# A change to a kernel

A Trainium2 kernel in Tile. Each change is traced through the code before it is run; then its result is given, and at the end why.

## The inputs

From the reference program:

~~~python
D_MODEL = 1024
BATCH = 1
SEQ = 256
DEPTH = 1
MLA_HEADS = 8
MLA_NOPE_DIM = 64
MLA_ROPE_DIM = 32
MLA_V_DIM = 64
MLA_Q_RANK = 256
MLA_KV_RANK = 128
MLA_WIDTH = MLA_HEADS * MLA_V_DIM
MOBA_HEADS = 8
MOBA_HEAD_DIM = 64
MOBA_WIDTH = MOBA_HEADS * MOBA_HEAD_DIM
MOBA_BLOCK = 256
MOBA_TOPK = 3
MOBA_Q_CHUNK = 16
ATTN_Q_BLOCK = 128
ROPE_THETA = 10000.0
EPS = 1e-6
N_BRANCHES = 2
IN_SIZES = (MLA_Q_RANK, MLA_KV_RANK, MLA_ROPE_DIM, MLA_WIDTH,
            MOBA_WIDTH, MOBA_WIDTH, MOBA_WIDTH, MOBA_WIDTH, N_BRANCHES * D_MODEL)
D_IN = MLA_Q_RANK + MLA_KV_RANK + MLA_ROPE_DIM + MLA_WIDTH + 4 * MOBA_WIDTH + N_BRANCHES * D_MODEL
DEPTH_2 = 2
N_MIXERS = 2
N_NSA_LAYERS = (DEPTH_2 + 1) // 2
N_DIFF_LAYERS = DEPTH_2 // 2
HEAD_DIM = 64
ROPE_DIM = HEAD_DIM // 4
ROPE_THETA_2 = 500000.0
NSA_HEADS = D_MODEL // HEAD_DIM
NSA_GROUPS = 4
NSA_HPG = NSA_HEADS // NSA_GROUPS
CMP_BLOCK = 32
CMP_STRIDE = 16
CMP_HIDDEN = 2 * HEAD_DIM
SEL_BLOCK = 64
SEL_TOPK = 16
def setup_inputs(seed=0):
    out = dict(first_inputs(seed))
    for name, value in second_inputs(seed + 1).items():
        if name != "x":
            out[name + "_2"] = value
    return out
def setup_inputs(seed=0):
    import zlib
    import numpy as np
    out = dict(_drawn_inputs(seed))
    spreads = {}
    factors = {'b_ada': 4.206,
     'g_post': 3.764,
     'g_q_lat': 8.0,
     'g_kv_lat': 4.502,
     'b_merge': 8.0,
     'ln_mix_g_2': 8.0,
     'ln_mlp_g_2': 2.907,
     'b_ada_2': 2.736,
     'nsa_b_gate_2': 8.0,
     'nsa_q_gain_2': 8.0,
     'nsa_k_gain_2': 8.0,
     'nsa_pe_k_2': 8.0,
     'nsa_pe_v_2': 3.619,
     'diff_q_gain_2': 8.0,
     'diff_k_gain_2': 8.0,
     'diff_lk1_2': 3.637,
     'diff_lq2_2': 8.0,
     'diff_lk2_2': 8.0,
     'diff_subln_g_2': 173.413}
    for name, (base, spread) in spreads.items():
        noise = np.random.default_rng([zlib.crc32(name.encode()), seed]).standard_normal(out[name].shape)
        drawn = base * np.exp(spread * noise) if base else spread * noise
        out[name] = __import__('jax').numpy.asarray(drawn.astype(out[name].dtype))
    for name, factor in factors.items():
        out[name] = (out[name] * factor).astype(out[name].dtype)
    return out
~~~

## The kernel

This version passes the check below. Parts that the changes do not touch are left out, as marked.

~~~python
import heapq
import math
from contextlib import ExitStack
import numpy as np
import concourse.bass as bass
import concourse.tile as tile
from concourse import mybir
from concourse._compat import with_exitstack
F32 = mybir.dt.float32
F32R = mybir.dt.float32r
BF16 = mybir.dt.bfloat16
I32 = mybir.dt.int32
# ... lines 13 to 16 left out
P = 128
# ... lines 18 to 46 left out
class Net:
    def __init__(self, ctx, tc, a, out):
# ... lines 49 to 59 left out
        self.tmp = pool("tmp", 6)
        self.gro = pool("gro", NGRO)
        self.small = pool("small", 4)
        self.ps = pool("ps", 2, space=PSUM)
# ... lines 64 to 67 left out
    def nm(self, s):
        self.names += 1
        return f"{s}_{self.names}"
    def bank(self, tag):
        return self.ps.tile([P, 512], F32, tag=tag, name=self.nm("ps" + tag))
    def t(self, pool, shape, dt, tag):
        return pool.tile(shape, dt, tag=tag, name=self.nm(tag))
    def tk(self):
        return self.t(self.tmp, [P, 512], F32, "tk")
    def small_(self, n, tag):
        return self.t(self.small, [P, n], F32, tag)
    def mm(self, out, lhsT, rhs, start, stop):
        n = 1
        for d in rhs.shape[1:]:
            n *= d
        if rhs.dtype == F32R:
            self.T += max(0.107, n * 0.000422)
        elif rhs.dtype == BF16:
            self.T += max(0.056, n * 0.000422)
        else:
            self.T += max(0.214, n * 0.00167)
        return self.nc.tensor.matmul(out, lhsT, rhs, start=start, stop=stop)
# ... lines 90 to 95 left out
    def step(self):
        due, _, gen = heapq.heappop(self.heap)
# ... lines 98 to 132 left out
        for it in items:
# ... lines 134 to 154 left out
    def split_hi(self):
# ... lines 156 to 161 left out
        if get is None:
            hi = self.t(self.wsp, [P, 2, 512], F32R, "wh")
            lo = self.t(self.wsp, [P, 2, 512], F32R, "wl")
        else:
            hi, lo = get[1]()
        self.nc.scalar.copy(hi[:, :, :n], r[:, :, :n])
        self.half = (r, hi, lo, n)
    def split_lo(self, later=False):
        r, hi, lo, n = self.half
        fs = [lambda k=k: self.nc.vector.tensor_tensor(out=lo[:, k, :n], in0=r[:, k, :n],
                                                       in1=hi[:, k, :n].bitcast(F32), op=ALU.subtract)
              for k in range(2)]
        self.split[self.n_split] = (hi, lo)
        self.n_split += 1
        if later:
            return fs
        for f in fs:
            f()
    def lend(self, key, j, name, get):
        self.lent[self.sub_of[key, j]] = (name, get)
    def room(self, i, keep):
        where = lambda k: self.lent[k][0] if k in self.lent else None
        w = where(i)
        n = sum(where(k) == w for k in range(keep, i + 1))
        return n <= (NSUB if w is None else self.cap.get(w, 1))
    def take(self, s, keep):
        while self.n_split <= min(s + self.look, len(self.subs) - 1) and self.room(self.n_split, keep):
            self.split_sub()
        return self.split[s]
    def plan_ada(self, parts):
        self.ada_steps = [(p, k) for p in parts for k in range(KT)]
        self.n_ada = 0
        self.n_ada_dma = 0
        self.ada_raw = {}
        self.ada_acc = None
        self.ada_open = False
        self.ada_done = set()
    def ada_step(self):
        (name, w, ccol, c0, fin), k = self.ada_steps[self.n_ada]
        while self.n_ada_dma < min(self.n_ada + NADA, len(self.ada_steps)):
            p, kd = self.ada_steps[self.n_ada_dma]
            r = self.t(self.adar, [P, 1024], F32, "adar")
            self.nc.sync.dma_start(out=r, in_=p[1][kd * P:(kd + 1) * P, p[3]:p[3] + 1024])
            self.ada_raw[self.n_ada_dma] = r
            self.n_ada_dma += 1
        r = self.ada_raw.pop(self.n_ada)
        v = self.nc.vector
        if k == 0:
            self.ada_acc = self.t(self.accp, [P, 1024], F32, "acc")
            ins = v.tensor_scalar(out=self.ada_acc, in0=r, scalar1=ccol[:, 0:1], scalar2=None, op0=ALU.mult)
            if self.n_ada == 0:
                self.tc.keep_in_program_order(ins)
        else:
            v.scalar_tensor_tensor(out=self.ada_acc, in0=r, scalar=ccol[:, k:k + 1], in1=self.ada_acc,
                                   op0=ALU.mult, op1=ALU.add)
        self.n_ada += 1
        if k == KT - 1:
            self.ada_open = True
            def finish(acc):
                if "G" in name:
                    yield from self.hold_for(lambda: self.n_grow < NGRO, 1.0)
                fin(acc)
                self.ada_done.add(name)
                self.ada_open = False
            self.spawn(finish(self.ada_acc), 2.5)
    def ada_proc(self):
        while self.n_ada < len(self.ada_steps):
            yield from self.hold_for(lambda: not self.ada_open, 0.5)
            self.ada_step()
            yield ADA_US[self.phase]
    def ada_need(self, name):
        self.until(lambda: name in self.ada_done)
    def cols_from_acc(self, acc):
        r = self.small_(8, "colsum")
        for g in range(2):
            ps = self.bank("C")
            for i in range(4):
                self.tr(ps[:, i * P:(i + 1) * P], acc[:, (4 * g + i) * P:(4 * g + i + 1) * P])
            self.nc.vector.tensor_reduce(out=r[:, 4 * g:4 * g + 4], in_=ps.rearrange("p (n k) -> p n k", k=P),
                                         axis=AX.X, op=ALU.add)
# ... lines 242 to 249 stand in the diff
        r = out if out is not None else self.small_(16, "rstd")[:, :n]
        p = m.shape[0]
        self.nc.gpsimd.tensor_tensor(out=r[:p], in0=m, in1=self.mhalf[:p, :n], op=ALU.pow)
        return r
    def rstd(self, ss, n, width):
        m = self.small_(16, "rstm")[:, :n]
        p = ss.shape[0]
        self.nc.vector.tensor_scalar(out=m[:p], in0=ss, scalar1=1.0 / width, scalar2=EPS,
                                     op0=ALU.mult, op1=ALU.add)
        return self.pow_half(m[:p], n)
    def sq_half(self, src, ss):
        self.nc.scalar.activation(out=self.tk(), in_=src, func=AF.Square, scale=1.0 / 32, accum_out=ss)
    def rstd2(self, ss):
        m = self.small_(1, "rstm1")
        self.nc.vector.tensor_scalar(out=m, in0=ss[:, 0:1], scalar1=ss[:, 1:2], scalar2=EPS, op0=ALU.add, op1=ALU.add)
        return self.pow_half(m, 1, self.small_(1, "rstd1"))
    def xn_halves(self, t, r):
        x0, x1 = self.tk(), self.tk()
        self.nc.vector.tensor_scalar(out=x0, in0=self.x[:, t, 0:512], scalar1=r[:, 0:1], scalar2=None, op0=ALU.mult)
        self.nc.scalar.activation(out=x1, in_=self.x[:, t, 512:1024], func=AF.Copy, scale=r[:, 0:1])
        return x0, x1
    def new_h(self, t):
        return (self.t(self.hT, [P, KT, P], F32R, f"hTh{t}"), self.t(self.hT, [P, KT, P], F32R, f"hTl{t}"))
    def h_half(self, xg, hl, g, ab):
        nc = self.nc
        hi, lo = hl
        ps = self.bank("C")
        for i in range(4):
            self.tr(ps[:, i * P:(i + 1) * P], xg[:, i * P:(i + 1) * P])
        full = self.tk().rearrange("p (k n) -> p k n", k=4)
        for i in range(4):
            k = 4 * g + i
            if g == 1:
                nc.scalar.activation(out=full[:, i], in_=ps[:, i * P:(i + 1) * P], func=AF.Identity,
                                     scale=ab[:, 1, k:k + 1], bias=ab[:, 0, k:k + 1])
            else:
                nc.vector.tensor_scalar(out=full[:, i], in0=ps[:, i * P:(i + 1) * P], scalar1=ab[:, 1, k:k + 1],
                                        scalar2=ab[:, 0, k:k + 1], op0=ALU.mult, op1=ALU.add)
        if g == 1:
            nc.vector.tensor_copy(hi[:, 4:8], full)
        else:
            nc.scalar.copy(hi[:, 0:4], full)
        nc.vector.tensor_tensor(out=lo[:, 4 * g:4 * g + 4], in0=full,
                                in1=hi[:, 4 * g:4 * g + 4].bitcast(F32), op=ALU.subtract)
    def h_proc(self, t, ss, name, acts):
        xn = self.xn_halves(t, self.rstd2(ss))
        yield L_NORM
        yield from self.hold_for(lambda: name + "1" in self.ada_done)
        hl = self.new_h(t)
        for g in range(2):
            self.h_half(xn[g], hl, g, self.ab[name])
        yield L_H
        for g in range(2):
            for k in range(4 * g, 4 * g + 4):
                acts[t][k] = (hl[0][:, k], hl[1][:, k])
            yield 0.5
    def act_T(self, src, hi, lo, scale=None, col=None):
        nc = self.nc
        ps = self.bank("C")
        for i in range(4):
            self.tr(ps[:, i * P:(i + 1) * P], src[:, i * P:(i + 1) * P])
        psv = ps.rearrange("p (k n) -> p k n", k=4)
        sc = col if col is not None else scale
        if sc is None:
            nc.scalar.copy(hi, psv)
            nc.vector.tensor_tensor(out=lo, in0=psv, in1=hi.bitcast(F32), op=ALU.subtract)
        else:
            nc.scalar.activation(out=hi, in_=psv, func=AF.Copy, scale=sc)
            nc.vector.scalar_tensor_tensor(out=lo.rearrange("p k n -> p (k n)"), in0=ps, scalar=sc,
                                           in1=hi.bitcast(F32).rearrange("p k n -> p (k n)"),
                                           op0=ALU.mult, op1=ALU.subtract)
    def turn(self, src, dst, k0, scale=None, col=None):
        hi = self.t(self.uT, [P, 4, P], F32R, "uTh")
        lo = self.t(self.uT, [P, 4, P], F32R, "uTl")
        self.act_T(src, hi, lo, scale, col)
        yield L_TURN
        for k in range(4):
            dst[k0 + k] = (hi[:, k], lo[:, k])
    def prods(self, t, bank, acts, n, key, pairs, nk, keep=None, k0=0, fin=None):
        al = acts[t]
        for j in pairs:
            s = self.sub_of[key, j]
            k = k0 + 2 * j
            self.until(lambda: al[k] is not None and al[k + 1] is not None)
            wh, wl = self.take(s, s if keep is None else keep)
            for i in range(2):
                (xh, xl), h, l = al[k + i], wh[:, i, :n], wl[:, i, :n]
                self.mm(bank[:, :n], xh, h, k + i == 0, False)
                self.mm(bank[:, :n], xh, l, False, False)
                self.mm(bank[:, :n], xl, h, False, k + i == nk - 1)
            if fin is not None and j == pairs[-1]:
                fin(t, bank[:, :n])
            self.pump()
    def chunk(self, key, acts, n, evac, tag="B"):
        nk = len(acts[0])
        pairs = list(range(nk // 2))
        for t in range(2):
            self.prods(t, self.bank(tag), acts, n, key, pairs, nk, self.sub_of[key, 0] if t == 0 else None, fin=evac)
    def chunk2(self, ka, na, eva, kb, nb, evb, acts, held=6):
        keep = self.sub_of[ka, 0]
        bs = {}
        m = held - 4
        lo, hi, al = list(range(m)), list(range(m, 4)), [0, 1, 2, 3]
        for t in range(2):
            self.prods(t, self.bank("B"), acts, na, ka, al, 8, keep if t == 0 else None, fin=eva)
            bs[t] = self.bank("S")
            self.prods(t, bs[t], acts, nb, kb, lo, 8, keep if t == 0 else None, fin=None if hi else evb)
        for t in range(2):
            if hi:
                self.prods(t, bs[t], acts, nb, kb, hi, 8, self.sub_of[kb, m] if t == 0 else None, fin=evb)
    def out_proj(self, key, acts, fin, held=6):
        b0 = [self.bank("B") for _ in range(2)]
        k0, k1 = key + "0", key + "1"
        m = 8 - held
        if m:
            for t in range(2):
                self.prods(t, b0[t], acts, 512, k0, list(range(m)), 8, self.sub_of[k0, 0] if t == 0 else None)
        keep = self.sub_of[k0, m]
        for t in range(2):
            kp = keep if t == 0 else None
            self.prods(t, b0[t], acts, 512, k0, list(range(m, 4)), 8, kp, fin=lambda t, b: fin(t, 0, b))
            self.prods(t, self.bank("O"), acts, 512, k1, [0, 1, 2, 3], 8, kp, fin=lambda t, b: fin(t, 1, b))
    def residual(self, name, nxt, acts, last=False):
        nc = self.nc
        v = nc.vector
        ss = {}
        def f(t, n, ps):
            o = slice(512 * n, 512 * n + 512)
            self.ada_need(name)
            tt = self.tk()
            v.tensor_tensor(out=tt, in0=ps, in1=self.grow[name][:, o], op=ALU.mult)
            self.add_x(t, n, tt, ss, nxt, acts, last)
            if t == 1 and n == 1:
                self.n_grow -= 1
        return f
    def add_x(self, t, n, tt, ss, nxt, acts, last=False):
        o = slice(512 * n, 512 * n + 512)
        xs = self.x[:, t, o]
        self.nc.vector.tensor_tensor(out=xs, in0=xs, in1=tt, op=ALU.add)
        if last:
            self.nc.sync.dma_start(out=self.out[0].rearrange("(t p) d -> p t d", p=P)[:, t, o], in_=xs)
            return
        if n == 0:
            ss[t] = self.small_(2, "ssx")
        self.sq_half(xs, ss[t][:, n:n + 1])
        if n == 1:
            self.spawn(self.h_proc(t, ss[t], nxt, acts))
    @staticmethod
    def empty(k):
        return [[None] * k for _ in range(2)]
    def setup(self):
        nc, a = self.nc, self.a
        c = self.const
        sync, gp = nc.sync, nc.gpsimd
        self.x = self.t(self.act, [P, 2, D], F32, "x")
# ... lines 405 to 412 stand in the diff
        gp.iota(jp, pattern=[[1, P]], base=0, channel_multiplier=-1)
        self.ident = self.t(c, [P, P], F32, "ident")
        nc.vector.tensor_scalar(out=self.ident, in0=jp, scalar1=0.0, scalar2=None, op0=ALU.is_equal)
        self.identb = self.t(c, [P, P], BF16, "identb")
        nc.vector.tensor_copy(self.identb, self.ident)
        self.maskb2 = self.t(c, [P, 2, P], BF16, "maskb2")
        self.maskb = self.maskb2[:, 0]
        nc.vector.tensor_scalar(out=self.maskb, in0=jp, scalar1=0.0, scalar2=NEG, op0=ALU.is_gt, op1=ALU.mult)
        nc.vector.tensor_copy(self.maskb2[:, 1], self.maskb)
        self.cdup = self.t(c, [P, 8, 2], F32, "cdup")
        self.zerob = self.t(c, [P, 8], BF16, "zerob")
        nc.vector.memset(self.zerob, 0.0)
        self.early = {("vmb", t): self.bank("O") for t in range(2)}
        scratch = self.early["vmb", 1][:, 0:256].rearrange("p (a b) -> p a b", a=2)
        for _ in range(8):
            self.mm(scratch, self.identb, self.maskb2, True, True)
        ps = self.bank("C")
        self.tr(ps[:, 0:32], crow, self.ident[0:32, 0:32])
        self.T = 4.0
        self.cs = self.t(c, [P, 16], F32, "cs")
        self.silu(self.cs[:, 0:8], ps[:, 0:8])
        self.cols1 = self.t(c, [P, 24], F32, "cols1")
        nc.vector.tensor_copy(self.cols1, ps[:, 8:32])
    def mid_setup(self):
        self.nc.vector.tensor_copy(self.cdup, self.cs[:, 0:8, None].to_broadcast([P, 8, 2]))
        nc, a = self.nc, self.a
        c = self.const
        gp = nc.gpsimd
        rows = self.t(self.setp, [P, P], F32, "rows")
        rows2 = self.t(self.setp, [P, P], F32, "rows2")
        gp.memset(rows, 0.0)
        gp.memset(rows2, 0.0)
        self.pos_i = self.t(self.rotp, [P, 2], I32, "posi")
        self.rows, self.rows2 = rows, rows2
        inv = self.inv = self.t(self.rotp, [P, 40], F32, "inv")
        for i in range(32):
            gp.memset(inv[:, i:i + 1], float(INV1[i]))
        for i in range(8):
            gp.memset(inv[:, 32 + i:33 + i], float(INV2[i]))
        def ld(dst, r0, src, n):
            nc.gpsimd.dma_start(out=dst[r0:r0 + n, :], in_=src.rearrange("(r p) -> r p", p=P))
        self.posi2 = self.t(self.rotp, [P, 2], I32, "posi2")
        for dst, src in ((self.pos_i, "positions"), (self.posi2, "positions_2")):
            nc.gpsimd.dma_start(out=dst, in_=a[src].rearrange("b (t p) -> p (b t)", p=P),
                                allow_slow_non_contiguous=True)
        ld(rows, 8, a["c_2"][0], 8)
        ld(rows, 24, a["ln_mix_g_2"].rearrange("l d -> (l d)"), 16)
        ld(rows, 40, a["ln_mlp_g_2"].rearrange("l d -> (l d)"), 16)
        ld(rows, 56, a["g_q_lat"][0], 2)
        ld(rows, 58, a["g_kv_lat"][0], 1)
        ld(rows, 59, a["diff_subln_g_2"][0], 1)
        for r0, n, src in ((60, 1, a["nsa_q_gain_2"]), (61, 3, a["nsa_k_gain_2"][0]), (64, 1, a["diff_q_gain_2"]),
                           (65, 1, a["diff_k_gain_2"])):
            for h in range(2):
                nc.gpsimd.dma_start(out=rows[r0:r0 + n, 64 * h:64 * h + 64], in_=src)
        ld(rows, 66, a["nsa_pe_k_2"][0].rearrange("l d -> (l d)"), 16)
        ld(rows, 82, a["nsa_pe_v_2"][0].rearrange("l d -> (l d)"), 16)
        for i in range(2):
            ld(rows2, 16 + 32 * i, a["b_ada_2"][i][0:2048], 16)
            ld(rows2, 32 + 32 * i, a["b_ada_2"][i][3072:5120], 16)
        gr = self.gr = self.t(self.rotp, [P, 5, 16], F32, "grow16")
        for i, src in enumerate((a["nsa_q_gain_2"][0], a["nsa_k_gain_2"][0, 1], a["nsa_k_gain_2"][0, 2],
                                 a["diff_q_gain_2"][0], a["diff_k_gain_2"][0])):
            nc.gpsimd.dma_start(out=gr[:, i], in_=bass.AP(tensor=src.tensor, offset=src.offset, ap=[[0, P], [1, 16]]))
    def silu(self, dst, src):
        th = self.t(self.setp, [P, 8], F32, "silu_t")
        self.nc.scalar.activation(out=th, in_=src, func=AF.Tanh, scale=0.5)
        self.nc.vector.tensor_scalar(out=th, in0=th, scalar1=0.5, scalar2=0.5, op0=ALU.mult, op1=ALU.add)
        self.nc.vector.tensor_tensor(out=dst, in0=th, in1=src, op=ALU.mult)
    def late_setup(self):
        nc, a = self.nc, self.a
        c = self.const
        v, gp = nc.vector, nc.gpsimd
        ps = self.bank("C")
        self.tr(ps[:, 0:P], self.rows)
        self.tr(ps[:, P:2 * P], self.rows2)
        self.cols = self.t(c, [P, 2, P], F32, "cols")
        v.tensor_copy(self.cols, ps[:, 0:2 * P].rearrange("p (a b) -> p a b", a=2))
        self.silu(self.cs[:, 8:16], self.cols[:, 0, 8:16])
        self.gq_cmp = self.t(c, [P, 1], F32, "gqcmp")
# ... lines 493 to 503 left out
    def rotary(self):
        nc, c, v = self.nc, self.const, self.nc.vector
        inv = self.inv
        tmp = self.tk()[:, 0:480].rearrange("p (i a b) -> p i a b", i=6, a=2)
# ... lines 508 to 511 left out
        ang = tmp[:, 0]
# ... lines 513 to 517 left out
        k = tmp[:, 1]
        v.tensor_scalar(out=k, in0=ang, scalar1=1.0 / TWO_PI, scalar2=MAGIC, op0=ALU.mult, op1=ALU.add)
        v.tensor_scalar(out=k, in0=k, scalar1=MAGIC, scalar2=None, op0=ALU.subtract)
# ... lines 521 to 525 left out
        sn = tmp[:, 2]
        hs = tmp[:, 3]
        nc.scalar.activation(out=sn, in_=ang, func=AF.Sin)
        nc.scalar.activation(out=hs, in_=ang, func=AF.Sin, scale=0.5)
        cs = tmp[:, 4]
        v.tensor_tensor(out=cs, in0=hs, in1=hs, op=ALU.mult)
        v.tensor_scalar(out=cs, in0=cs, scalar1=-2.0, scalar2=1.0, op0=ALU.mult, op1=ALU.add)
        ns = tmp[:, 5]
# ... lines 534 to 559 left out
    def plan(self):
# ... lines 561 to 614 left out
        def fin_cols(name, scale, bcols, gcols):
            def f(acc):
# ... lines 617 to 619 left out
                v.tensor_tensor(out=ab, in0=self.cols_from_acc(acc), in1=bcols(), op=ALU.add)
# ... lines 621 to 623 left out
        def fin_row(name, brow):
            def f(acc):
                g = self.t(self.gro, [P, 1024], F32, "grow")
                self.bcast_row(g, brow, 1024)
                self.row_from_acc(acc, g)
# ... lines 629 to 656 left out
    def start(self):
# ... lines 658 to 670 left out
        def advance():
            while loads:
# ... lines 673 to 677 left out
                else:
                    if len(units) >= used[0] + 8:
                        return
                    _, g, j = it
# ... lines 682 to 700 left out
        def warm(n):
            for _ in range(n):
                self.mm(scratch, self.identb, self.maskb2, True, True)
        def sums(g, los=()):
            los = list(los)
            acc = self.t(sp, [P, 512], F32, "acc0")
            accv = acc.rearrange("p (s n) -> p s n", s=2)
# ... lines 708 to 721 left out
            return acc
# ... lines 723 to 728 left out
        def pe_rows(g, acc):
            ps = self.bank("C")
            self.mm(ps[:, 0:8], self.identb, self.zerob, True, False)
            for k in range(2 * N_DVE[g], 8):
                u = units["u", g, k // 2][:, k % 2]
                for n in range(4):
                    self.mm(ps[:, 2 * n:2 * n + 2], u[:, n // 2, (n % 2) * P:(n % 2 + 1) * P], self.cdup[:, k],
# ... lines 736 to 741 left out
            for n in range(4):
                self.mm(ps[:, 2 * n:2 * n + 2], acc[:, n * P:(n + 1) * P], self.ones[:, 0:2], False, n == 3)
# ... lines 744 to 746 left out
        def h_pair(g, ps, tp):
# ... lines 748 to 754 left out
            full = self.tk().rearrange("p (i t n) -> p i t n", i=2, t=2)
# ... lines 756 to 759 left out
            la = nc.scalar.copy(hl[0][0][:, kk], full[:, :, 0])
            self.split_lo()
            v.tensor_copy(hl[1][0][:, kk], full[:, :, 1])
            for t in range(2):
                lv = v.tensor_tensor(out=hl[t][1][:, kk], in0=full[:, :, t], in1=hl[t][0][:, kk].bitcast(F32),
                                     op=ALU.subtract)
# ... lines 766 to 771 left out
            for _ in range(2):
# ... lines 773 to 785 left out
        acc = sums(0)
        warm(WARM[1])
        los = h_pair(0, pe_rows(0, acc), tp)
        for g in range(3):
            acc = sums(g + 1, los)
# ... lines 791 to 793 left out
            ps = pe_rows(g + 1, acc)
# ... lines 795 to 830 left out
    def soft(self, ps, segs, sums, pool):
# ... lines 832 to 841 left out
        p = self.tk() if pool is None else self.t(pool, [P, 512], F32, "P")
# ... lines 843 to 845 left out
    def trans_p(self, p, n, pool):
# ... lines 847 to 850 left out
        self.nc.scalar.copy(pt[:, 0:n * P], c[:, 0:n * P])
        return pt
    def causal(self, ps, c0):
        self.mm(ps[:, c0:c0 + P], self.identb, self.maskb, False, True)
    def causal2(self, out):
        self.mm(out, self.identb, self.maskb2, False, True)
    def heads_attention(self, pool, qk, v, sums, obanks, ready, done):
        items = []
        for h in range(8):
            st = {}
            def s1(h=h, st=st):
                q, k = qk(h)
                ps = self.bank("S")
                self.mm(ps[:, 0:P], q[:, 0:P], k[:, 0:P], True, False)
                self.causal(ps, 0)
                self.mm(ps[:, P:3 * P], q[:, P:2 * P], k[:, 0:2 * P], True, False)
# ... lines 867 to 870 left out
            def s3(h=h, st=st):
# ... lines 872 to 875 left out
                self.mm(obanks[0][:, o], pt[:, 0:P], v[0][:, o], True, True)
                self.mm(obanks[1][:, o], pt[:, P:2 * P], v[0][:, o], True, False)
                self.mm(obanks[1][:, o], pt[:, 2 * P:3 * P], v[1][:, o], False, True)
# ... lines 879 to 882 left out
    def gate_out(self, obanks, sums, sz, dst):
        v = self.nc.vector
        for t in range(2):
            r = self.small_(16, "rsum")
            v.reciprocal(r[:, 0:8], sums[:, t])
            o = self.tk()
# ... lines 889 to 893 left out
    def block1(self, acts):
        nc, a = self.nc, self.a
        v = nc.vector
        with self.tc.tile_pool(name="b1", bufs=1, reuse_waits="tile") as pool, \
                self.tc.tile_pool(name="b1p", bufs=2, reuse_waits="tile") as pp:
# ... lines 899 to 909 left out
            def rope(dst, src, t, nh, half, tc_, ts_, view, sview=None):
                sview = sview or view
                tmp = self.t(pp, [P, 512], F32, "rt")
                tv = tmp[:, 0:nh * 2 * half].rearrange("p (h s d) -> p h s d", s=2, d=half)
# ... lines 914 to 921 left out
            def ev_lat(t, ps):
                ss = self.small_(2, "sslat")
                tok = self.tk()
# ... lines 925 to 930 left out
                nc.scalar.copy(kr[:, 64:96], ps[:, 384:416])
# ... lines 932 to 935 left out
            def k_rope(t, kr):
# ... lines 937 to 941 left out
                nc.scalar.copy(kT[64:96, :, t * P:(t + 1) * P], c[64:96, None, 0:P].to_broadcast([32, 8, P]))
# ... lines 943 to 954 left out
            def up_q(t, g):
                c = self.bank("C")
                for k in range(2):
                    self.mm(c[:, :384], latT[:, k, t * P:(t + 1) * P], wuq[:, k, 384 * g:384 * g + 384], k == 0, k == 1)
                q = self.tk()
# ... lines 960 to 969 left out
                nc.scalar.copy(qT[0:96, 4 * g:4 * g + 4, t * P:(t + 1) * P],
# ... lines 971 to 973 left out
            def up_k(g):
                c = self.bank("C")
                for i in range(2):
                    self.mm(c[0:64, i * 256:(i + 1) * 256], kv[:, 2 * g + i, 0], latT[:, 2], True, True)
                nc.scalar.copy(kT[0:64, 2 * g:2 * g + 2], c[0:64].rearrange("p (h n) -> p h n", h=2))
                yield 1.2
                flags.add(("k", g))
            def up_v(t):
                c = self.bank("C")
                self.mm(c.rearrange("p (h d) -> p h d", d=64), latT[:, 2, t * P:(t + 1) * P], kv[:, :, 1], True, True)
                nc.scalar.copy(vm[t], c)
# ... lines 985 to 1011 left out
            def ev_v(t, ps):
                nc.scalar.copy(vb[t], ps)
# ... lines 1014 to 1018 left out
            def ev_rope(i, scale):
                def f(t, ps):
                    tok = self.t(pp, [P, 512], F32, "ropeo")
                    nc.scalar.copy(tok, ps)
# ... lines 1023 to 1092 left out
            def ev_ob(n):
                def f(t, ps):
# ... lines 1095 to 1098 left out
                    def fin():
                        hi, lo = yh[t][0][:, 4 * n:4 * n + 4], yh[t][1][:, 4 * n:4 * n + 4]
                        self.act_T(m[:, t, o], hi, lo, scale=0.5)
                        yield L_TURN
                        for k in range(4):
                            ya[t][4 * n + k] = (hi[:, k], lo[:, k])
# ... lines 1105 to 1117 left out
            def fin_y(t, n, ps):
# ... lines 1119 to 1122 left out
                if n == 1:
                    r = self.rstd2(ssy[t])
                    for i in range(2):
                        tt = self.tk()
# ... lines 1127 to 1136 left out
    def head_norm(self, ps, nh, dst, twice=False):
# ... lines 1138 to 1141 left out
        nc.scalar.copy(dv[:, :, 0], ps.rearrange("p (h d) -> p h d", d=64))
        sq = self.tk()
# ... lines 1144 to 1150 left out
    def part_rope(self, pp, x, nh, gi, t):
        v = self.nc.vector
        xv = x.rearrange("p (h d) -> p h d", d=64)
        tmp = pp.tile([P, 8, 16], F32, tag="prt", name=self.nm("prt"), bufs=2)
        for s in range(2):
            v.tensor_tensor(out=tmp[:, :nh, 8 * s:8 * s + 8], in0=xv[:, :, 8 - 8 * s:16 - 8 * s],
# ... lines 1157 to 1159 left out
        v.tensor_tensor(out=xv[:, :, 0:16], in0=xv[:, :, 0:16], in1=tmp[:, :nh], op=ALU.add)
    def nsa(self, acts):
        nc, a = self.nc, self.a
        v, gp = nc.vector, nc.gpsimd
        with self.tc.tile_pool(name="ns", bufs=1, reuse_waits="tile") as pool, \
                self.tc.tile_pool(name="nsp", bufs=3, reuse_waits="tile") as pp:
# ... lines 1166 to 1208 left out
            def ev_c(t, ps):
                nc.scalar.copy(kc[t], ps)
                if t == 1:
                    self.spawn(compress(), 1.2)
            def compress():
                consts()
                for i in range(2):
# ... lines 1216 to 1219 left out
                    for t in range(2):
# ... lines 1221 to 1223 left out
                        for h in range(2):
                            src = c[64 * h:64 * h + 64, 0:256].rearrange("p (g n) -> p g n", g=2)
                            eng = (nc.scalar.copy, v.tensor_copy)[h]
# ... lines 1227 to 1234 left out
                    for j in range(16):
                        self.mm(c[:, 0:80].rearrange("p (g n) -> p g n", n=16), w1[:, j], R[:, :, 2 * j:2 * j + 241:16],
# ... lines 1237 to 1247 left out
                    self.mm(c2[0:64, 0:64], hk, ck2[:, i], True, True)
# ... lines 1249 to 1262 left out
                    else:
# ... lines 1264 to 1266 left out
                        for g in range(2):
                            self.mm(c3[:, 64 * g:64 * g + 64], sel[:, g], kc_, True, True)
# ... lines 1269 to 1275 left out
            def ev_kv(i):
                def f(t, ps):
                    nc.scalar.copy(vs[t][:, i], ps[:, 256:512])
# ... lines 1279 to 1281 left out
                    def fin():
# ... lines 1283 to 1287 left out
                        hi, lo = kTh[:, :, i, P * t:P * t + P], kTl[:, :, i, P * t:P * t + P]
                        nc.scalar.activation(out=hi, in_=src, func=AF.Copy, scale=gcol)
                        v.scalar_tensor_tensor(out=lo, in0=src, scalar=gcol, in1=hi.bitcast(F32),
                                               op0=ALU.mult, op1=ALU.subtract)
# ... lines 1292 to 1300 left out
            def put_q(t, ps, G, p0, nh, name):
# ... lines 1302 to 1309 left out
                def g():
# ... lines 1311 to 1318 left out
                    for e in range(2):
# ... lines 1320 to 1323 left out
                        v.scalar_tensor_tensor(out=dst[b], in0=src[a], scalar=gcol, in1=dst[a].bitcast(F32),
                                               op0=ALU.mult, op1=ALU.subtract)
# ... lines 1326 to 1340 left out
            def cmp_item(G, t):
                st = {}
                def s1():
                    ps = self.bank("S")
                    for j in range(4):
                        self.mm(ps[:, 32 * j:32 * j + 32], qc[G, t][:, j], Kbd[:, 2 * G + j // 2],
                                True, True)
                    s = self.tk()[:, 0:P].rearrange("p (h n) -> p h n", n=16)
# ... lines 1349 to 1352 left out
                    v.tensor_tensor(out=s, in0=s, in1=m[:, :, None].to_broadcast([P, 8, 16]), op=ALU.subtract)
# ... lines 1354 to 1363 left out
                def s3():
                    self.mm(ob[G, t], st["pt"][:, 0:P], got["V"][:, G], False, True)
                    finish(G, t)
                return s1, s2, s3
            def finish(G, t):
                o = self.tk()
                nc.scalar.copy(o, ob[G, t])
                self.spawn(self.turn(o, oT[t], 4 * G), 1.2)
                flags.add(f"o{G}{t}")
            def att_items(G, t):
# ... lines 1374 to 1378 left out
                for gi, hs in enumerate(groups):
                    st = {}
                    def s1(hs=hs, st=st):
# ... lines 1382 to 1385 left out
                        for i, h in enumerate(hs):
                            sc = ps[:, 256 * i:256 * i + 2 * w].rearrange("p (b n) -> p b n", b=2)
                            q = qr[G, t][:, (h % 8) // 2, h % 2]
                            self.mm(sc, q, kTh[:, h // 4, :, 0:w], True, False)
                            self.mm(sc, q, kTl[:, h // 4, :, 0:w], False, False)
# ... lines 1391 to 1405 left out
                    def s3(hs=hs, st=st, gi=gi):
                        pt = st["pt"]
                        if gi == 0:
                            ob[G, t] = self.bank("O")
                            self.mm(ob[G, t], self.identb, self.zerob[:, None, :].to_broadcast([P, 64, 8]), True, False)
                        for i, h in enumerate(hs):
                            o = ob[G, t][:, 64 * (h % 8):64 * (h % 8) + 64]
                            gsl = slice(64 * (h // 4), 64 * (h // 4) + 64)
                            for b in range(2):
                                for kk in range(t + 1):
                                    c = (2 * i + b) * (t + 1) + kk
                                    self.mm(o, pt[:, c * P:(c + 1) * P], vs[kk][:, b, gsl], False, False)
# ... lines 1418 to 1442 left out
    def mlp(self, i, acts, nxt_name):
# ... lines 1444 to 1446 left out
        def ev_in(p):
            def f(t, ps):
                r = self.tk()
# ... lines 1450 to 1454 left out
        with self.tc.tile_pool(name="mw", bufs=MLP_RING, reuse_waits="tile") as pool:
# ... lines 1456 to 1463 left out
            y = [[self.bank(g) for g in ("O", "S")] for _ in range(2)]
# ... lines 1465 to 1481 left out
    def diff(self, acts):
        nc, a = self.nc, self.a
        v = nc.vector
        with self.tc.tile_pool(name="df", bufs=1, reuse_waits="tile") as pool, \
                self.tc.tile_pool(name="dfp", bufs=4, reuse_waits="tile") as pp:
# ... lines 1487 to 1490 left out
            def lam():
# ... lines 1492 to 1497 left out
                v.tensor_tensor(out=nlam, in0=ls[:, 1:2], in1=ls[:, 0:1], op=ALU.subtract)
# ... lines 1499 to 1523 left out
            def ev_v(hf):
                def f(t, ps):
                    nc.scalar.copy(dv[hf][t], ps)
# ... lines 1527 to 1530 left out
            def fin_t(hf, t):
                o = obs[hf, t]
                sq = self.tk()
# ... lines 1534 to 1537 left out
                ot = self.tk()
# ... lines 1539 to 1541 left out
            def item(hf, t, hs, last):
# ... lines 1543 to 1546 left out
                def s1():
                    pcs = []
                    sums = self.t(pool, [P, 2, 4], F32, f"dsum{hf}{t}{hs[0]}")[:, :, 0:nh]
                    for c in range(2):
                        ps = self.bank("S")
                        for i, h in enumerate(hs):
                            self.mm(ps[:, i * n:(i + 1) * n], qT[hf][64 * c:64 * c + 64, h, P * t:P * t + P],
# ... lines 1554 to 1570 left out
                def s3():
# ... lines 1572 to 1574 left out
                    for i, h in enumerate(hs):
                        o = slice(P * h, P * h + P)
                        for kk in range(t + 1):
                            c = (t + 1) * i + kk
                            self.mm(obs[hf, t][:, o], pt[:, c * P:(c + 1) * P], dv[hf][kk][:, o], kk == 0, kk == t)
# ... lines 1580 to 1625 left out
    for i, (shape, dtype) in enumerate(_OUTS):
# ... lines 1627 to 1633 left out
~~~

## The check

Each version is built for the chip and then run in the instruction-level simulator with its race detector on. The run must end, and the outputs must be finite and agree with the reference within bounds. A version can fail by a data race, a semaphore race, a deadlock, NaN or inf, wrong values, a read of memory that it has not written, or a refusal by the build. The simulator fills memory that was never written with NaN and refuses most reads of bytes that still belong to an earlier tile. Tile gives a tile its slot at its first write; tiles of one tag take their slots in the order in which the code first writes them, while other ready work may be reordered; a deadlock over slots is found when the kernel is built.

## Change 1, to the kernel above

~~~diff
--- before.py
+++ after.py
@@ -242,8 +242,13 @@
         return r
     def row_from_acc(self, acc, dst):
         for n in range(2):
+            a = acc[:, n * 512:(n + 1) * 512]
+            hi, lo = (self.t(self.tmp, [P, 512], F32R, "tk") for _ in range(2))
+            self.nc.scalar.copy(hi, a)
+            self.nc.vector.tensor_tensor(out=lo, in0=a, in1=hi.bitcast(F32), op=ALU.subtract)
             ps = self.bank("C")
-            self.mm(ps, self.ones, acc[:, n * 512:(n + 1) * 512], True, True)
+            self.mm(ps, self.onesr, hi, True, False)
+            self.mm(ps, self.onesr, lo, False, True)
             self.nc.vector.tensor_tensor(out=dst[:, n * 512:(n + 1) * 512], in0=ps,
                                          in1=dst[:, n * 512:(n + 1) * 512], op=ALU.add)
     def pow_half(self, m, n, out=None):
@@ -405,8 +410,9 @@
         crow = self.t(self.setp, [32, P], F32, "crow")
         for r0, n, src in ((0, 8, a["c"][0]), (8, 8, a["g_pre"][0]), (16, 16, a["b_ada"][0][0:2048])):
             sync.dma_start(out=crow[r0:r0 + n], in_=src.rearrange("(r p) -> r p", p=P))
-        self.ones = self.t(c, [P, P], F32, "ones")
-        nc.vector.memset(self.ones, 1.0)
+        self.onesr = self.t(c, [P, P], F32R, "ones")
+        nc.vector.memset(self.onesr, 1.0)
+        self.ones = self.onesr.bitcast(F32)
         self.mhalf = self.t(c, [P, 16], F32, "mhalf")
         nc.vector.memset(self.mhalf, -0.5)
         jp = self.t(self.setp, [P, P], I32, "jp")
~~~

### Trace

1. The hunks in order:
- `row_from_acc`: each of two trips now takes two `tk` tiles (`tmp`, F32R, [128, 512]) named `hi` and `lo`, adds a ScalarE copy and a VectorE subtract, and replaces one F32 matmul into a `C` bank by two F32R matmuls.
- `setup`: the constant with tag "ones" becomes F32R under `self.onesr`; `self.ones` becomes its F32 bitcast. Shape and bytes are unchanged.

2. Names and the first write. `self.onesr` is written by `nc.vector.memset(self.onesr, 1.0)` in `setup`, on the whole 128x128 tile. `pe_rows` still reads `self.ones[:, 0:2]` beside an F32 `acc`, so that matmul sees two F32 operands. The bitcast keeps the same tile, and `act_T` already applies `hi.bitcast(F32)` to whole tiles coming from `turn`. No unwritten byte is read.

3. Is a memset to F32R legal? The element is four bytes and the destination is SBUF; 1.0 is exact at any reduced mantissa. Printed lines write F32R from ScalarE copies, VectorE `tensor_copy` and `tensor_tensor`, but no printed line memsets F32R. The Trainium skill does not say whether this dtype is accepted by memset. This stays a residual build risk, with no refusal shown.

4. Arithmetic, trip n=0: `a = acc[:, 0:512]`, `hi` is its F32R rounding, and `lo = a - hi` is written in F32R. Both matmuls use lhsT [128,128] of ones and rhs [128,512], giving [128,512] column sums on every partition. The sum of `hi` and `lo` restores almost all of `a`. Trip n=1, the last, takes columns 512:1024. Both operands are F32R, so there is no mixed dtype. The values hold.

5. PSUM. `[P, 512]` F32 is 2048 bytes, one bank. The first matmul has start True and covers all 128 partitions and 512 columns; the second has start False and stop True, so it accumulates where the first set the bits. The Trainium skill's PSUM page states that `first_mm` clears the bank's bits over the written quadrants and that a later matmul without it adds where they are set. No other group is opened on `ps` between them. The VectorE add reads `ps` after both, by Tile's dependency. The accumulation closes here.

6. Slots of `tk`: `tmp` has 6. At n=0 `hi` and `lo` take two; at n=1 two more. The readers of `hi` are the subtract and the first matmul; the reader of `lo` is the second matmul. All are written before trip n=1 asks for a tile, and none needs a later `tk`. So the routine never needs more than two at once to advance.

7. Can `tk` tiles held across yields starve it? `h_proc` holds `x0` and `x1` over `yield L_NORM` and the wait for `name + "1"`. With t=0 and t=1 both waiting, four are held, and `hi`, `lo` make six. Trip n=1's `hi` would have to wait on an older held `x0`, whose readers are written later in the code, only if no other of the six slots comes free. Those readers are transposes, needing a `C` bank and not the new `hi`. Of the two `C` slots, the n=0 row bank empties into `dst`, and the n=1 row bank gets its first write only after `hi` exists. A later `h_half` first writes its own `C` bank after the row bank in tag order, however. So a cycle would need `hi` to wait on `x0`, `x0`'s transpose on a `C` slot behind the row's `ps`, and `ps` on `hi`.

8. Does the printed code form that cycle? It needs a row finish to run while both `h_proc` generators hold halves. `residual` calls `self.ada_need(name)` before its first `self.tk()`, so the row it uses is finished before those halves are made. A later row is gated by `self.n_grow < NGRO`; `n_grow` falls at t=1, n=1, after `add_x` has spawned the second `h_proc`. The parts' order, `NGRO` and the hold lengths are in left-out lines. If column parts precede, `name + "1"` is already done and the halves last only about `L_NORM`. The cycle is thus possible in shape, but not shown.

9. Timing. `mm` charges 2 × 0.216 instead of 0.855 to `self.T`, so spawned work shifts slightly; `until` conditions still guard flags. New ScalarE and VectorE accesses are ordered by Tile, and no semaphore is hand-written. No race is opened.

10. Weighing: no certain fault was found. The riskiest new access is the extra pair of `tk` slots under held halves, with `ada_need` ahead of `tk()` as the limiting line; the F32R memset ranks next. The forecast is a pass, with slot deadlock and build refusal as the remaining doubts.

Verdict before the run: it passes the check (chance of passing: 66 in 100).

### Result

The version was refused by the build.

~~~text
AssertionError: memset: ap has dtype dt.float32r, which MEMSET cannot write (the compiler back end fails NEFF generation with NCC_IXCG864, an ISA check); memset a float32 bitcast of the access pattern instead, ap.bitcast(dt.float32), which fills it with the constant's float32 bits (a float32r matmul truncates the low 12 mantissa bits of whatever the tile holds)
  line 1636, in kernel: tile_two_blocks(tc, aps, outs[0])
  line 1611, in tile_two_blocks: Net(ctx, tc, aps, out).build()
  line 819, in build: self.setup()
  line 414, in setup: nc.vector.memset(self.onesr, 1.0)
~~~

## Trying a fix

Step 3 of the trace left this fault open as a build risk: the message says that MEMSET cannot write float32r, and line 414 is `nc.vector.memset(self.onesr, 1.0)`. The repair must write the same bytes through the float32 view, `self.ones`, which the next line already makes.

~~~diff
--- before.py
+++ after.py
@@ -412,6 +412,6 @@
             sync.dma_start(out=crow[r0:r0 + n], in_=src.rearrange("(r p) -> r p", p=P))
         self.onesr = self.t(c, [P, P], F32R, "ones")
-        nc.vector.memset(self.onesr, 1.0)
         self.ones = self.onesr.bitcast(F32)
+        nc.vector.memset(self.ones, 1.0)
         self.mhalf = self.t(c, [P, 16], F32, "mhalf")
         nc.vector.memset(self.mhalf, -0.5)
~~~

The memset now has a float32 destination, the form that the message asks for, and fills all 128 by 128 elements before any reader. The low 12 mantissa bits of 1.0 are zero, so truncation loses nothing. No tile or byte is added. What remains is a second fault that the refusal hid: the two extra `tk` tiles per trip against six slots, and a write through the bitcast not being tracked for `self.onesr`, which is unlikely. Chance of passing: 84 in 100.

The patched version passed the check.

The run confirms that the refusal is gone and that no second fault lay behind it in the check; the patched version was not run on a chip. The patch cures the fault, and the forecast's two doubts, the `tk` slots and the tracking of the bitcast write, did not come true. It adds no order and gives up nothing of the change: `self.onesr` stays F32R and both F32R matmuls remain.

## Why change 1 failed

The rule that decides the case comes from the builder's message: a memset takes its dtype from the access pattern it is handed, and float32r is not one that MEMSET can write. Before the change the line was legal because `self.ones` was declared F32. An F32 bitcast names the same bytes of the same tile, so the matmuls can still read the constant as F32R.

On a chip. The build refuses this version, so no program exists and nothing reaches a chip.

The trace in hindsight. Step 3 visited the right line but did not settle it. It noted that "no printed line memsets F32R" and closed with "no refusal shown"; step 10 then ranked the memset below a slot cycle that step 8 had left as "possible in shape, but not shown".

The printed code could raise the suspicion: float32r tiles there are written by copies, `activation` and elementwise operations, while the printed memsets write F32 or BF16 tiles. It could not prove a refusal without the builder's rule.

Step 7's cycle is not borne out: the patched version makes the same `tk` and `C` requests and met no deadlock in the check.

To carry over. When a tile is float32r, whether retyped or new, check each instruction that fills it: a memset must be handed an access pattern of a dtype that it can write, such as a float32 bitcast of the tile, even though copies and elementwise operations write float32r directly.
